# A change to a kernel

A Trainium2 kernel in raw Bass. Each change is traced through the code before it is run; then its result is given, and at the end why.

## The inputs

From the reference program:

~~~python
D_MODEL = 1024
BATCH = 1
SEQ = 512
DEPTH = 1
N_META = 16
EPS = 1e-6
ROPE_THETA = 10000.0
GLA_HEADS = 4
GLA_DK = 64
GLA_DV = 128
GLA_LOWRANK = 16
GLA_GATE_NORM = 16.0
GLA_CHUNK = 64
DSA_HEADS = 8
DSA_HD = 64
IDX_HEADS = 8
IDX_HD = 64
TOPK_MAX = 256
Q_BLOCK = 128
D_FF = 2816
GLA_WIDTH = GLA_HEADS * GLA_DV
DSA_WIDTH = DSA_HEADS * DSA_HD
MIX_WIDTH = GLA_WIDTH + DSA_WIDTH
IN_SIZES = (GLA_HEADS * GLA_DK, GLA_HEADS * GLA_DK, GLA_WIDTH, GLA_WIDTH, GLA_LOWRANK,
            DSA_WIDTH, DSA_WIDTH, DSA_WIDTH, IDX_HEADS * IDX_HD, IDX_HD, IDX_HEADS)
IN_COLS = sum(IN_SIZES)
kernel_name = "hymba_gla_dsa_macaron"
_drawn_inputs = setup_inputs
def setup_inputs(seed: int = 0) -> dict:
    key = jax.random.key(seed)
    ks = jax.random.split(key, 20)
    f32 = jnp.float32
    def w(k, shape, fan_in):
        return jax.random.normal(k, shape, f32) * (fan_in ** -0.5)
    def gain(k, shape):
        return 1.0 + 0.02 * jax.random.normal(k, shape, f32)
    return {
        "x": jax.random.normal(ks[0], (BATCH, SEQ, D_MODEL), f32),
        "meta_tokens": jax.random.normal(ks[1], (N_META, D_MODEL), f32),
        "ffn1_norm": gain(ks[2], (DEPTH, D_MODEL)),
        "ffn1_w_gate": w(ks[3], (DEPTH, D_MODEL, D_FF), D_MODEL),
        "ffn1_w_up": w(ks[4], (DEPTH, D_MODEL, D_FF), D_MODEL),
        "ffn1_w_down": w(ks[5], (DEPTH, D_FF, D_MODEL), D_FF),
        "mix_norm": gain(ks[6], (DEPTH, D_MODEL)),
        "w_in": w(ks[7], (DEPTH, D_MODEL, IN_COLS), D_MODEL),
        "gla_w_a2": w(ks[8], (DEPTH, GLA_LOWRANK, GLA_HEADS * GLA_DK), GLA_LOWRANK),
        "gla_b_a": 0.01 * jax.random.normal(ks[9], (DEPTH, GLA_HEADS * GLA_DK), f32),
        "gla_head_norm": gain(ks[10], (DEPTH, GLA_DV)),
        "w_out": w(ks[11], (DEPTH, MIX_WIDTH, D_MODEL), MIX_WIDTH),
        "ffn2_norm": gain(ks[12], (DEPTH, D_MODEL)),
        "ffn2_w_gate": w(ks[13], (DEPTH, D_MODEL, D_FF), D_MODEL),
        "ffn2_w_up": w(ks[14], (DEPTH, D_MODEL, D_FF), D_MODEL),
        "ffn2_w_down": w(ks[15], (DEPTH, D_FF, D_MODEL), D_FF),
        "final_norm": gain(ks[16], (D_MODEL,)),
    }
def setup_inputs(seed=0):
    import zlib
    import numpy as np
    out = dict(_drawn_inputs(seed))
    spreads = {}
    factors = {'ffn1_norm': 4.279,
     'mix_norm': 2.689,
     'gla_b_a': 8.0,
     'gla_head_norm': 6.431,
     'ffn2_norm': 7.825,
     'final_norm': 2.857}
    for name, (base, spread) in spreads.items():
        noise = np.random.default_rng([zlib.crc32(name.encode()), seed]).standard_normal(out[name].shape)
        drawn = base * np.exp(spread * noise) if base else spread * noise
        out[name] = __import__('jax').numpy.asarray(drawn.astype(out[name].dtype))
    for name, factor in factors.items():
        out[name] = (out[name] * factor).astype(out[name].dtype)
    return out
~~~

## The kernel

This version passes the check below. Parts that the changes do not touch are left out, as marked.

~~~python
import math
from contextlib import ExitStack
import concourse.bass as bass
from concourse import mybir
F32 = mybir.dt.float32
F32R = mybir.dt.float32r
U8 = mybir.dt.uint8
ALU = mybir.AluOpType
ACT = mybir.ActivationFunctionType
AX_X = mybir.AxisListType.X
P = 128
D = 1024
KT = D // P
META, SEQ = 16, 512
TOK = META + SEQ
# ... lines 16 to 22 left out
TOPK = min(256, SEQ // 4)
# ... lines 24 to 40 left out
KEYS = [(0, TOPK)] + [(TOPK + 100 * i, 100) for i in range((TOK - TOPK) // 100)]
BLK = [(META, TOPK - META)] + KEYS[1:]
SEEN = [s + n for s, n in BLK]
MASK_AT = [sum(SEEN[:b]) for b in range(len(BLK))]
NWIN = SEQ // P
WIN = [(META + P * w, P) for w in range(NWIN)] + [(0, META)]
FEED = [NWIN] + list(range(NWIN - 1))
LEVELS = [1, 2, 4, 8, 16, 32, 64]
NLV = len(LEVELS) + 1
RC_WIN = [0, 1, 2, 3, 9]
RC_BLK = [4, 5, 6, 7, 8]
# ... lines 52 to 58 left out
def tokens_of(norm):
    return slice(0, TOK) if norm < 2 else slice(META, TOK)
Q_PART = [(0, META, SEQ)]
IQ_PART = [(0, TOPK, TOK - TOPK)]
def parts_of(norm):
    return [(0, 0, HALF), (1, HALF, HALF)] if norm < 2 else [(0, META, SEQ)]
def as_parts(ap, norm):
    return halves(ap) if norm < 2 else ap
def build(nc, x, meta, ffn1, ffn2, mix_norm, w_in, w_a2, b_a, head_norm, w_out, final_norm,
          cos_t, sin_t, out):
    ctx = ExitStack()
    with ctx:
        def sb(name, shape, dt=F32, scope=ctx):
            return scope.enter_context(nc.sbuf_tensor(name, shape, dt))
        def sem(name):
            return ctx.enter_context(nc.semaphore(name))
        ps = ctx.enter_context(nc.psum_tensor("ps", [P, 8, 512], F32))
# ... lines 76 to 81 left out
        rstd = sb("rstd", [P, TOK])
# ... lines 83 to 85 left out
        ident = sb("ident", [P, P])
        ones = sb("ones", [P, P])
# ... lines 88 to 110 left out
        lvm = sb("lvm", [P, len(LEVELS), P], U8)
        small = sb("small", [P, 112])
        rcol = small[:, 0:10]
# ... lines 114 to 124 left out
        xb = sb("xb", [P, 2, TOK], F32, gla_scope)
# ... lines 126 to 137 left out
        og = dv[:, 0:NWIN, :]
        nba = small[:, 48:50]
        def at_win(w, t, e):
            c = ((e * NWIN + w) * 2 + t) * P
# ... lines 142 to 146 left out
        x_loaded = [sem(f"x_loaded{t}") for t in range(5)]
        const_loaded, mix_loaded = sem("const_loaded"), sem("mix_loaded")
        vecs_turned, vecs_kept = sem("vecs_turned"), sem("vecs_kept")
        c_zero, consts, lv_step = sem("c_zero"), sem("consts"), sem("lv_step")
        x_turned, x_kept = sem("x_turned"), sem("x_kept")
        h_done, sq_done, ss_zero, ss_done = sem("h_done"), sem("sq_done"), sem("ss_zero"), sem("ss_done")
        x_hi, x_lo = sem("x_hi"), sem("x_lo")
        norm_sum, var_done, inv_done, rstd_done = sem("norm_sum"), sem("var_done"), sem("inv_done"), sem("rstd_done")
        gate_scaled, up_scaled, silu_done = sem("gate_scaled"), sem("up_scaled"), sem("silu_done")
        a_prod, a_hi, a_lo = sem("a_prod"), sem("a_hi"), sem("a_lo")
        ikw_loaded = sem("ikw_loaded")
        tables_done, pj_kept = sem("tables_done"), sem("pj_kept")
        iw_scaled, ga_scaled = sem("iw_scaled"), sem("ga_scaled")
        swapped = [sem(f"swapped{i}") for i in range(13)]
        rope_sin, rope_cos, rope_done = sem("rope_sin"), sem("rope_cos"), sem("rope_done")
        iq_his, iq_los, iqs_stacked = sem("iq_his"), sem("iq_los"), sem("iqs_stacked")
# ... lines 163 to 168 stand in the diff
        z_done, gate_neg, gate_abs, gate_exp, gate_ln, gate_g, gate_cum = (
            sem("z_done"), sem("gate_neg"), sem("gate_abs"), sem("gate_exp"), sem("gate_ln"), sem("gate_g"),
            sem("gate_cum"))
        gqk_scaled, lv_diff, lv_exp, lv_x, lv_mm, at_done = (
            sem("gqk_scaled"), sem("lv_diff"), sem("lv_exp"), sem("lv_x"), sem("lv_mm"), sem("at_done"))
        kd_turned, kd_kept, s_mm, s_new, o_mm = (
            sem("kd_turned"), sem("kd_kept"), sem("s_mm"), sem("s_new"), sem("o_mm"))
        o_sq, o_sum, o_var, o_inv, o_rstd, gr_kept, gr_silu, m_hi, m_lo = (
            sem("o_sq"), sem("o_sum"), sem("o_var"), sem("o_inv"), sem("o_rstd"), sem("gr_kept"),
            sem("gr_silu"), sem("m_hi"), sem("m_lo"))
        gr_turned, gn_kept, o_turned = sem("gr_turned"), sem("gn_kept"), sem("o_turned")
        qk_done, lg_done, exp_done = sem("qk_done"), sem("lg_done"), sem("exp_done")
        p_turned, pt_dve, pt_act = sem("p_turned"), sem("pt_dve"), sem("pt_act")
        pv_done, sum_inv, o_scaled = sem("pv_done"), sem("sum_inv"), sem("o_scaled")
        r_spread, r_kept, tail_done, tail_min = sem("r_spread"), sem("r_kept"), sem("tail_done"), sem("tail_min")
        kd_ready, qe_ready, kd_diff, kd_exp, qe_exp, el_exp = (
# ... lines 185 to 198 left out
        def x_cols(n):
            t = n // 2
            return (META + t * P, P) if t < 4 else (0, META)
# ... lines 202 to 211 left out
        def keep_y(eng, half):
            eng.wait_ge(rstd_done, 4)
            for t in range(4):
                eng.wait_ge(y_turned, 4 * half + t + 1)
                src, dst = ps[:, 4 * half + t, :], xin[:, t, 512 * half:512 * half + 512]
                if half:
                    eng.activation(dst, src, ACT.Copy, scale=rout[:, t:t + 1]).then_inc(y_kept_act, 1)
                else:
                    eng.tensor_scalar(dst, src, rout[:, t:t + 1], None, ALU.mult).then_inc(y_kept, 1)
        def swap_r(sp, swap, n):
            sp.wait_ge(pj_kept, 5 + n + 1)
            if n < 4:
                sp.wait_ge(rope_done, 5)
            else:
                sp.wait_ge(q_roped, n - 3)
            c = META if n < 4 else 0
            swap(5 + n, pjb[:, n, c:], sw[:, n % 4, c:])
        V_BANKS = {M_GV: [4, 5, 6, 7, 2], M_DV: [0, 1, 2, 3, 4]}
        INDEX = [(b0 + c, hd) for b0 in (1, 3) for hd in range(HEADS) for c in range(2)]
# ... lines 231 to 237 stand in the diff
            return (t01 if g == 1 else xb if g % 2 else xa)[:, :, 0:SEQ]
        LV_DVE = 4
        def lv_bank(g):
            return 2 if g % 2 else 0
        kdt = pjb[:, 4:6, :].rearrange("p t n -> p (t n)")[:, 0:len(FEED) * 2 * P].rearrange(
            "p (j t n) -> p j t n", j=len(FEED), t=2)
        N_KD = META + (NWIN - 1) * P
        kdx = mask[:, MASK_AT[-1] + SEEN[-1] - 2 * N_KD:].rearrange("p (t n) -> p t n", t=2)
        S = mask[:, 0:NWIN * 2 * DV].rearrange("p (w t n) -> p w t n", w=NWIN, t=2)
        qe = ikga[:, :, 0:SEQ]
        gq_on, gk_on, gb_on = gq[:, :, META:TOK], gk[:, :, META:TOK], gb[:, :, META:TOK]
        o_square = [xa[:, 0, 0:SEQ], xa[:, 1, 0:SEQ]]
        o_ssq = small[:, 16:32].rearrange("p (w g) -> p w g", w=NWIN)
        o_r = small[:, 32:48].rearrange("p (w g) -> p w g", w=NWIN)
        def o_psum(w):
            return ps[:, 2 * (w % 2):2 * (w % 2) + 2, 0:2 * DV]
        def tokens(w):
            return slice(WIN[w][0], WIN[w][0] + P)
        def pe_mixer(pe, product, product_k, norm_product):
# ... lines 257 to 267 left out
            def v_unit(m0, q, blocks, between=None):
# ... lines 269 to 271 left out
                for b, (s, n) in enumerate(blocks):
# ... lines 273 to 276 left out
                    for k in range(2):
                        for c, (xx, ww) in enumerate(((xh, wh), (xl, wh), (xh, wl))):
# ... lines 279 to 282 left out
            def out_mm(n, k, dd, c):
# ... lines 284 to 289 left out
                return pe.matmul(ps[:, bank, :], ww[:, slot, k * 256 + dd * P:k * 256 + (dd + 1) * P],
                                 rr[:, tile, META:TOK], start=(starts and k == 0 and c == 0),
# ... lines 292 to 297 left out
                    for c in range(3):
                        mm = out_mm(n, k, dd, c)
                    if n >= 4 and k == 3 and dd == 0:
                        mm.then_inc(out_even, 1)
                if k == 3:
                    mm.then_inc(w_used, 1)
            def out_tiles(n):
                pe.wait_ge(w_split, H_OUT_U[n] + RING + 1)
                for dd in range(2):
                    for k in range(4):
                        for c in range(3):
                            mm = out_mm(n, k, dd, c)
                    if dd == 0:
                        mm.then_inc(out_even, 1)
                mm.then_inc(w_used, 1)
            pe.wait_ge(pj_kept, 4)
            v_unit(M_GV, 0, WIN)
            def turn_columns():
# ... lines 316 to 324 stand in the diff
                                      ident[64:64 + HEADS, 64:64 + HEADS])
                mm.then_inc(tok_turned, 1)
            v_unit(M_GV, 1, WIN, turn_columns)
            for q in range(2, 4):
                v_unit(M_GV, q, WIN)
            pe.wait_ge(iq_his, 8)
            pe.wait_ge(iqs_stacked, 8 * 16)
            pe.wait_ge(iks_stacked, 2 * 16)
            def dqk_step(k):
# ... lines 334 to 340 stand in the diff
            for n, (b, hd) in enumerate(INDEX):
                q = index_pair(n)
                if n == 0:
                    pe.wait_ge(v_kept, 1)
                elif n == 1:
# ... lines 346 to 352 stand in the diff
                    pe.wait_ge(relu_done, n - 2)
                s, w = BLK[b]
                for a, (k0, kn) in enumerate(key_parts(b)):
                    kn = max(kn, 256)
                    for part in range(2):
                        mm = pe.matmul(ps[0:w, 2 * q + a, 0:kn], iqs[:, hd, s:s + w], iks[:, part, k0:k0 + kn],
                                       start=(part == 0), stop=(part == 1))
                mm.then_inc(idx_done, 1)
                if n % 4 == 3:
                    dqk_step(n // 4)
            for t in range(2):
                q = 2 + t
                pe.wait_ge(relu_done, 31 + t)
                for a in range(2):
                    mm = pe.matmul(ps[:, 2 * q + a, 0:HALF], wa2[:, t, :], ga[0:N_GA, a * HALF:(a + 1) * HALF],
                                   start=True, stop=True)
                mm.then_inc(z_done, 1)
# ... lines 370 to 378 left out
            for q in range(4):
                v_unit(M_DV, q, KEYS)
# ... lines 381 to 410 left out
            def turn_probs(n, t):
# ... lines 412 to 415 left out
                for c in range(b + 1):
                    sc, wc = KEYS[c]
                    mm = pe.transpose(ps[0:wc, 4 + t % 2, c * w:(c + 1) * w], lg[0:w, n % 4, sc:sc + wc],
                                      ident[0:w, 0:w])
                mm.then_inc(p_turned, 1)
            def values(p):
# ... lines 422 to 433 left out
                for c in range(b + 1):
                    wc = KEYS[c][1]
# ... lines 436 to 440 left out
            def spread_sums(i, t):
# ... lines 442 to 444 left out
                for hd in range(HEADS):
                    e, j = HD * (hd % 2), hd // 2
                    mm = pe.matmul(ps[e:e + HD, 4 + t % 2, j * w:(j + 1) * w],
                                   rinv[i % 2][0:w, hd:hd + 1].broadcast_to([w, HD]), ident[0:w, 0:w],
# ... lines 449 to 484 left out
            def turn_kd(c):
# ... lines 486 to 488 left out
                for j in (2 * c, 2 * c + 1):
                    s, n = WIN[FEED[j]]
                    for t in range(2):
                        col = (2 * (j % 2) + t) * P
                        mm = pe.transpose(ps[0:n, 4 + c, col:col + P], kdx[:, t, s:s + n], ident[:, :])
                mm.then_inc(kd_turned, 1)
            def feed_states():
                pe.wait_ge(kd_kept, 3)
                for j, w in enumerate(FEED):
                    n = WIN[w][1]
# ... lines 499 to 504 left out
            def turn_gates(pair):
                if pair == 0:
                    pe.wait_ge(s_new, 1 + 2 * (NWIN - 1))
                else:
                    pe.wait_ge(gn_kept, 2)
                for w in range(NWIN):
                    for t in range(2):
                        c = (2 * (w % 2) + t) * P
                        mm = pe.transpose(ps[:, 4 + w // 2, c:c + P], gr[pair][:, t, tokens(w)], ident[:, :])
                mm.then_inc(gr_turned, 1)
            def level(g):
# ... lines 516 to 525 left out
                for w in range(NWIN):
                    for t in range(2):
                        for e in range(2):
# ... lines 529 to 533 left out
                            else:
                                x = lv_x_of(g)[rows, t, w * P:(w + 1) * P]
                                c = (2 * w + t) * 64
                                mm = pe.matmul(ps[:, lv_bank(g) + e, c:c + 64], x,
                                               x.rearrange("p (m a b) -> p m a b", a=2, b=LEVELS[g - 1])[:, :, 1, :],
# ... lines 539 to 580 left out
            def turn_outputs(w):
                pe.wait_ge(o_gated, GLA_HEADS * (w + 1))
                for hd in range(GLA_HEADS):
                    mm = pe.transpose(ps[:, 2 * (w % 2), hd * P:(hd + 1) * P], og[:, w, hd * DV:(hd + 1) * DV],
                                      ident[:, :])
# ... lines 586 to 606 left out
            for n in range(4, 8):
                if n == 4:
                    pe.wait_ge(g_lo, NWIN)
# ... lines 610 to 657 left out
            t = TURNS.index((True, n))
            eng.wait_ge(p_turned, n + 1)
            if n >= 3:
                eng.wait_ge(pv_done, n - 2)
            src, dst = ps[:, 4 + t % 2, 0:(b + 1) * w], pt[:, n % 3, 0:(b + 1) * w]
            if by_dve(n):
                eng.tensor_copy(dst, src).then_inc(pt_dve, 1)
            else:
                eng.activation(dst, src, ACT.Copy).then_inc(pt_act, 1)
        def act_mixer(act, hi, prep_hi, root):
            def keep_part(bank, dst, u, parts):
                ((_, t, n),) = parts
                act.wait_ge(w_used, u + RING + 1)
                act.activation(dst[:, t:t + n], ps[:, bank, 0:n], ACT.Copy).then_inc(pj_kept, 1)
            def keep(bank, dst, rows, u, i=None):
                act.wait_ge(w_used, at(i, 4, u + RING + 1))
# ... lines 674 to 680 stand in the diff
            for m in range(5):
                hi(U_MIX + m + 2)
                if m == 1:
                    root(1)
                if m < 4:
                    keep_part(2 * m, iq[:, m, :], U_MIX + m, IQ_PART)
                elif m == 4:
                    keep(0, ik[0:HD, :], HD, U_MIX + m)
            for m in range(4):
                act.wait_ge(rope_done, m + 1)
                for e in range(2):
                    rows = slice(HD * e, HD * (e + 1))
                    act.activation(iqs[rows, 2 * m + e, TOPK:TOK], iq[rows, m, TOPK:TOK], ACT.Copy).then_inc(iq_his, 1)
            hi(U_MIX + M_GV + 2)
            act.wait_ge(rope_done, 5)
            act.activation(iks[0:HD, 0, :], ik[0:HD, :], ACT.Copy).then_inc(ik_his, 1)
            for q in range(1, 4):
                hi(U_MIX + M_GV + q + 2)
            keep_v(gv[:, :, :], M_GV, WIN, RC_WIN, 2)
            for n, (b, hd) in enumerate(INDEX):
# ... lines 701 to 731 left out
            keep_v(dv[:, :, :], M_DV, KEYS, RC_BLK, 5)
# ... lines 733 to 761 left out
            for p in range(PAIRS):
                for n in (2 * p, 2 * p + 1):
# ... lines 764 to 769 left out
                    if n == 22:
                        act.wait_ge(gate_cum, 2 * len(WIN))
# ... lines 772 to 775 left out
                    if n == 27:
                        act.activation(elast[:, 0:2 * (NWIN - 1)].rearrange("p (t w) -> p t w", t=2),
                                       gb[:, :, META + P - 1:META + (NWIN - 1) * P:P], ACT.Exp,
# ... lines 779 to 788 left out
            def level_take(g):
                b = LEVELS[g - 1]
                act.wait_ge(lv_mm, g + 1)
                for m in range(P // (2 * b)):
                    rows = slice(2 * b * m, 2 * b * m + b)
                    src = ps[rows, lv_bank(g):lv_bank(g) + 2, :].rearrange("p e n -> p (e n)").rearrange(
                        "p (g m b) -> p g m b", g=4 * NWIN, b=b)
                    dst = AT[rows, 0:4 * NWIN * P].rearrange("p (g m a b) -> p g m a b", g=4 * NWIN, a=2, b=b)
                    last = act.activation(dst[:, :, m, 1, :], src[:, :, m, :], ACT.Copy)
                last.then_inc(at_act, 1)
            def kd_keep(c):
                act.wait_ge(kd_turned, c + 1)
                for j in (2 * c, 2 * c + 1):
                    if j % 2 and FEED[j - 1] != NWIN:
                        continue
                    n, cnt = WIN[FEED[j]][1], 1 if c == 0 else 2
                    act.activation(kdt[0:n, j:j + cnt, :, :].rearrange("p j t n -> p (j t n)"),
                                   ps[0:n, 4 + c, 2 * P * (j % 2):2 * P * (j % 2 + cnt)], ACT.Copy).then_inc(kd_kept, 1)
            def keep_gates(pair):
                act.wait_ge(gr_turned, pair + 1)
                for half in range(2):
                    dst = gr[pair][:, :, META + 2 * P * half:META + 2 * P * (half + 1)].rearrange(
# ... lines 811 to 828 left out
            for part in gr:
                act.activation(part[:, :, META:TOK], part[:, :, META:TOK], ACT.Silu).then_inc(gr_silu, 1)
# ... lines 831 to 855 left out
            square(3)
            root_o(3)
            gla_hi(2)
            hi(U_OUT + 6)
            gla_hi(3)
            hi(U_OUT + 7)
            for d in range(KT):
                if d in (1, 3):
                    hi(U_OUT + 8 + d // 2)
                prep_hi(2, d, H_OUT + d)
                if d >= 2:
                    act.wait_ge(ss_done, 2 * KT + d - 1)
                act.activation(t01[:, d % 2, META:TOK], h[:, d, META:TOK], ACT.Square).then_inc(sq2_done, 1)
        def dve_mixer(dve, prep, prep_lo):
            dve.wait_ge(rstd_done, 2)
            dve.wait_ge(mix_loaded, 48)
# ... lines 872 to 877 stand in the diff
                dve.tensor_tensor(x[0:rows, c:], x[0:rows, c:], cosr[0:rows, c:], ALU.mult).then_inc(rope_cos, 1)
                dve.wait_ge(rope_sin, n + 1)
                dve.wait_ge(rope_cos, n + 1)
                dve.tensor_tensor(x[0:rows, c:], x[0:rows, c:], s[0:rows, c:], ALU.add).then_inc(rope_done, 1)
            dve.tensor_scalar(nba, ba, -1.0, None, ALU.mult).then_inc(nba_done, 1)
            for m in range(4):
                rope(m, iq[:, m, :], sw[:, m, :], P, TOPK)
            dve.wait_ge(w_used, U_MIX + M_IKW + RING + 1)
            dve.scalar_tensor_tensor(out=halves(ga[64:64 + HEADS, :]), in0=ps[64:64 + HEADS, 0:2, 0:HALF],
                                     scalar=HEADS ** -0.5 * HD ** -0.5, in1=halves(rstd[64:64 + HEADS, :]),
                                     op0=ALU.mult, op1=ALU.mult).then_inc(iw_scaled, 1)
            dve.tensor_tensor(halves(ga[0:N_GA, :]), ps[G_COL:G_COL + N_GA, 0:2, 0:HALF],
                              halves(rstd[G_COL:G_COL + N_GA, :]),
# ... lines 891 to 902 stand in the diff
            for hd in range(HEADS):
                m, e = divmod(hd, 2)
                rows = slice(HD * e, HD * (e + 1))
                dve.wait_ge(iq_his, hd + 1)
                dve.tensor_tensor(iq_lo[rows, m, TOPK:TOK], iq[rows, m, TOPK:TOK],
                                  iqs[rows, hd, TOPK:TOK].bitcast(F32), ALU.subtract).then_inc(iq_los, 1)
            dve.wait_ge(w_used, U_MIX + M_GV + 3 + RING + 1)
            for b in range(2, len(WIN)):
                n = WIN[b][1]
                dve.tensor_scalar(gv[0:n, b, :], ps[0:n, V_BANKS[M_GV][b], :], rcol[0:n, RC_WIN[b]:RC_WIN[b] + 1], None,
                                  ALU.mult).then_inc(v_kept_dve, 1)
            for n, (b, hd) in enumerate(INDEX):
                w = BLK[b][1]
                sc = mask[0:w, MASK_AT[b]:MASK_AT[b] + SEEN[b]]
                weight = iwt[0:w, 8 * (b - 1) + hd:8 * (b - 1) + hd + 1]
                r = relu_buf[n % 3][0:w, 0:SEEN[b]]
                dve.wait_ge(relu_done, n + 1)
                if hd == 0:
                    dve.tensor_scalar(sc, r, weight, None, ALU.mult).then_inc(acc_done, 1)
                else:
                    dve.wait_ge(acc_done, n - 1)
                    dve.scalar_tensor_tensor(out=sc, in0=r, scalar=weight, in1=sc, op0=ALU.mult,
                                             op1=ALU.add).then_inc(acc_done, 1)
            dve.wait_ge(acc_done, 32)
            for b in range(len(BLK)):
                s, w = BLK[b]
                own = mask[0:w, MASK_AT[b] + s:MASK_AT[b] + s + w]
                if b == 0:
                    dve.memset(mask[0:w, MASK_AT[0]:MASK_AT[0] + META], 0.0).then_inc(tri_done, 1)
                    dve.tensor_copy(own, tri[0:w, 0:w]).then_inc(mask_done, 1)
                else:
                    dve.tensor_tensor(own, own, tri[0:w, 0:w], ALU.add).then_inc(tri_done, 1)
            dve.wait_ge(tri_done, 5)
            rounds = TOPK // 8
# ... lines 937 to 951 left out
            def select_end(pair):
                for c, top, sc in blocks(pair):
                    dve.wait_ge(top_taken, 2 * (pair + 1) * rounds + c + 1)
                    dve.tensor_scalar(sc, sc, TAKEN * 0.5, NEG, ALU.is_gt, ALU.mult).then_inc(mask_done, 1)
# ... lines 956 to 961 left out
            dve.wait_ge(lv_step, 5 * len(LEVELS))
            def masked(n):
# ... lines 964 to 969 left out
                if m < SEEN[b]:
                    first = stat[0:w, 4 + n % 4:5 + n % 4]
                    dve.wait_ge(tail_done, 2)
                    dve.tensor_tensor_reduce(out=lg[0:w, n % 4, m:SEEN[b]], in0=ps[0:w, TAIL_BANK, tail_cols(hd)],
                                             in1=mask[0:w, MASK_AT[b] + m:MASK_AT[b] + SEEN[b]], scale=-HD ** -0.5,
                                             scalar=3.0e38, op0=ALU.add, op1=ALU.min,
                                             accum_out=first).then_inc(tail_min, 1)
                    dve.wait_ge(tail_min, n + 1)
                dve.tensor_tensor_reduce(out=lg[0:w, n % 4, 0:m], in0=ps[0:w, qk_bank(n), 0:m],
                                         in1=mask[0:w, MASK_AT[b]:MASK_AT[b] + m], scale=-HD ** -0.5,
                                         scalar=first, op0=ALU.add, op1=ALU.min,
# ... lines 981 to 987 left out
            def scale_out(i):
# ... lines 989 to 991 left out
                dve.tensor_tensor(ospread[:, 0:4 * w], ps[:, pv_bank(i), 0:4 * w], ospread[:, 0:4 * w],
                                  ALU.mult).then_inc(o_scaled, 1)
# ... lines 994 to 998 left out
            def keep_fill(m):
                unit = M_GQK + m
                dve.wait_ge(w_used, U_MIX + unit + RING + 1)
                if m in (2, 3):
                    dve.tensor_tensor(halves(pja[:, 4 + m, :]), ps[:, 0:2, 0:HALF], halves(rstd[:, :]),
                                      ALU.mult).then_inc(gqk_scaled, 1)
                else:
                    bank = [0, 1, 0, 0, 0, 1, 6, 7][m]
                    dst = pja[:, 4 + m, :] if m < 4 else gr[(m - 4) // 2][:, m % 2, :]
                    dve.scalar_tensor_tensor(out=dst[:, META:TOK], in0=ps[:, bank, :], scalar=DK ** -0.5 if m < 2 else 1.0,
                                             in1=rstd[:, META:TOK], op0=ALU.mult,
                                             op1=ALU.mult).then_inc(gqk_scaled if m < 4 else gr_kept, 1)
            def gate_work(n):
                if n == 1:
                    dve.wait_ge(gate_ln, 1)
                    dve.wait_ge(gate_neg, 2)
                    dve.tensor_tensor(t01[:, :, :], t01[:, :, :], gb[:, :, :], ALU.add).then_inc(gate_g, 1)
                elif 2 <= n < 2 + 2 * len(WIN):
                    t, (s, w) = (n - 2) // len(WIN), WIN[(n - 2) % len(WIN)]
                    dve.wait_ge(gate_g, 1)
                    dve.tensor_tensor_scan(gb[:, t, s:s + w], ones[:, 0:w], t01[:, t, s:s + w], 0.0, ALU.mult,
                                           ALU.add).then_inc(gate_cum, 1)
                elif n in (12, 14):
                    dve.wait_ge(gate_cum, 2 * len(WIN))
                    level_diff(1, n // 14)
                elif n == 18:
                    dve.tensor_tensor(kdx[:, :, 0:META], gb[:, :, META - 1:META].broadcast_to([P, 2, META]), gb[:, :, 0:META],
                                      ALU.subtract).then_inc(kd_diff, 1)
                elif n == 20:
                    b4 = gb[:, :, META:N_KD].rearrange("p t (w n) -> p t w n", n=P)
                    x4 = kdx[:, :, META:N_KD].rearrange("p t (w n) -> p t w n", n=P)
                    dve.tensor_tensor(x4, b4[:, :, :, P - 1:P].broadcast_to([P, 2, NWIN - 1, P]), b4,
                                      ALU.subtract).then_inc(kd_diff, 1)
                elif n == 28:
                    dve.wait_ge(kd_exp, 1)
                    dve.wait_ge(gqk_scaled, 4)
                    dve.tensor_tensor(kdx, kdx, gk[:, :, 0:N_KD], ALU.mult).then_inc(kd_ready, 1)
                elif n in (30, 34):
                    level_x(1, n // 34)
                elif n == 36:
                    dve.wait_ge(qe_exp, 1)
                    dve.tensor_tensor(qe, qe, gq_on, ALU.mult).then_inc(qe_ready, 1)
            def level_diff(g, a):
# ... lines 1042 to 1044 left out
                s = LEVELS[g - 1]
                ref = b5[:, :, :, 0, s - 1:s].broadcast_to([P, 2, b5.shape[2], s])
# ... lines 1047 to 1050 left out
            def level_x(g, a):
# ... lines 1052 to 1054 left out
                dve.tensor_tensor(x5, x5, other, ALU.mult).then_inc(lv_x, 1)
# ... lines 1056 to 1079 left out
            def level_take(g):
                dve.wait_ge(lv_mm, g + 1)
                n16 = 4 * NWIN
                if g == 0:
                    src = ps[:, 0:4, :].rearrange("p e n -> p (e n)").rearrange("p (g n) -> p g n", n=P)
                    sel = ident[:, :].unsqueeze(1).broadcast_to([P, n16, P])
                    dve.tensor_tensor(AT[:, 0:n16 * P].rearrange("p (g n) -> p g n", n=P), src, sel,
                                      ALU.mult).then_inc(at_done, 1)
                else:
                    b = LEVELS[g - 1]
# ... lines 1090 to 1099 left out
                    sel = sel.unsqueeze(1).broadcast_to([P, n16] + list(sel.shape[1:]))
                    dve.copy_predicated(dst, sel, src).then_inc(at_done, 1)
            def states():
# ... lines 1103 to 1105 left out
                for w in range(1, NWIN):
                    dve.wait_ge(s_new, 2 * w - 1)
                    for t in range(2):
                        c = (2 * (w % 2) + t) * P
                        col = t * (NWIN - 1) + w - 1
                        dve.scalar_tensor_tensor(out=S[:, w, t, :], in0=S[:, w - 1, t, :], scalar=elast[:, col:col + 1],
                                                 in1=ps[:, 4 + w // 2, c:c + DV], op0=ALU.mult,
                                                 op1=ALU.add).then_inc(s_new, 1)
# ... lines 1114 to 1128 left out
            def add_early(d):
                dve.wait_ge(w_used, U_OUT + (d - 4) // 2 + RING + 1)
                part = h[:, d, META:TOK]
                dve.tensor_tensor(part, ps[:, EARLY_BANK[d], :], part, ALU.add).then_inc(h_early, 1)
            def mean_square(w):
                dve.wait_ge(o_sq, w + 1)
                dve.tensor_reduce(o_ssq[:, w, :], o_square[w % 2].rearrange("p (g n) -> p g n", n=DV), AX_X,
                                  ALU.add).then_inc(o_sum, 1)
                dve.wait_ge(o_sum, w + 1)
                dve.tensor_scalar(o_r[:, w, :], o_ssq[:, w, :], 1.0 / DV, EPS, ALU.mult, ALU.add).then_inc(o_var, 1)
                dve.wait_ge(o_var, w + 1)
                dve.reciprocal(o_r[:, w, :], o_r[:, w, :]).then_inc(o_inv, 1)
            def gate_out(w):
                dve.wait_ge(o_rstd, w + 1)
                for hd in range(GLA_HEADS):
                    t, e = divmod(hd, 2)
                    dve.scalar_tensor_tensor(out=og[:, w, hd * DV:(hd + 1) * DV], in0=o_psum(w)[:, e, t * DV:(t + 1) * DV],
                                             scalar=o_r[:, w, 2 * e + t:2 * e + t + 1], in1=gr[t][:, e, tokens(w)],
                                             op0=ALU.mult, op1=ALU.mult).then_inc(o_gated, 1)
            def gla_lo(w):
                dve.wait_ge(g_hi, w + 1)
                dve.scalar_tensor_tensor(out=al[:, 4:8, tokens(w)], in0=ps[:, 2 * (w % 2), :].rearrange(
                    "p (j n) -> p j n", j=4), scalar=hn, in1=ah[:, 4:8, tokens(w)].bitcast(F32), op0=ALU.mult,
# ... lines 1152 to 1172 left out
            def add_out(d):
# ... lines 1174 to 1179 left out
                part = h[:, d, META:TOK]
                dve.tensor_tensor(part, ps[:, OUT_BANK[d], :], part, ALU.add).then_inc(h_done, 1)
            def add_square(d):
                dve.wait_ge(sq2_done, d + 1)
                dve.wait_ge(ss_done, 2 * KT + d)
                dve.tensor_tensor(ss[:, META:TOK], ss[:, META:TOK], t01[:, d % 2, META:TOK], ALU.add).then_inc(ss_done, 1)
# ... lines 1186 to 1196 left out
        def _(sp):
            def load(u, src, dst_view, i=None):
                slot = u % RING
                sp.wait_ge(w_split, at(i, RING, u + 1))
                sp.dma_start(dst_view(raw[:, slot, :]), src).then_inc(w_in_slot[slot], 16)
            def cols(n=P):
                return lambda s: s.rearrange("p (k n) -> p k n", k=KT)[:, :, 0:n]
            def load_x(t):
                sp.dma_start(xin[:, t, :], x[t * P:(t + 1) * P, :]).then_inc(x_loaded[t], 16)
            load_x(0)
            load_x(1)
            sp.dma_start(xin[0:META, 4, :], meta).then_inc(x_loaded[4], 16)
            for n, g in enumerate([ffn1[0], mix_norm, ffn2[0], final_norm]):
                sp.dma_start(vec_rows[KT * n:KT * (n + 1), :], g.rearrange("(k p) -> k p", p=P)).then_inc(const_loaded, 16)
            sp.dma_start(vec_rows[4 * KT:4 * KT + 2, :], b_a.rearrange("(k p) -> k p", p=P)).then_inc(const_loaded, 16)
            sp.dma_start(vec_rows[4 * KT + 2:4 * KT + 3, :], head_norm.rearrange("(k p) -> k p", p=P)).then_inc(const_loaded, 16)
            load_x(2)
            load_x(3)
            def ffn_loads(weights, u0):
# ... lines 1216 to 1220 left out
                for f0, cnt in GROUPS:
                    with sp.Fori(0, cnt // 2) as i:
# ... lines 1223 to 1226 left out
                    u += 2 * cnt
                    with sp.Fori(0, KT // RING) as i:
                        for j in range(RING):
                            c = (i * RING + j) * P
                            load(u + j, down_v[:, f0:f0 + cnt, bass.ds(c, P)],
                                 lambda s: s.rearrange("p (k n) -> p k n", k=KT)[:, 0:cnt, :], i)
                    u += KT
            ffn_loads(ffn1, U_FFN1)
            win_v = w_in.rearrange("(k p) n -> p k n", p=P)
            def load_mix(m):
                u = U_MIX + m
                if m < M_IKW:
                    load(u, win_v[:, :, C_IQ + m * P:C_IQ + (m + 1) * P], cols())
                elif m == M_IKW:
                    slot = u % RING
                    sp.wait_ge(w_split, u + 1)
                    for c, src, n in ((0, C_IK, N_IKW), (G_COL, C_GA, N_GA)):
                        dst = raw[:, slot, :].rearrange("p (k n) -> p k n", k=KT)[:, :, c:c + n]
                        sp.dma_start(dst, win_v[:, :, src:src + n]).then_inc(ikw_loaded if c == 0 else w_in_slot[slot], 16)
                elif M_DQK <= m < M_DV or m >= M_GQK:
                    c = (C_DQK + (m - M_DQK) * P if m < M_DV else C_GQK + (m - M_GQK) * P if m < M_GR
                         else C_GR + (m - M_GR) * P)
                    load(u, win_v[:, :, c:c + P], cols())
                else:
                    c, q = (C_GV, m - M_GV) if m < M_DQK else (C_DV, m - M_DV)
                    load(u, win_v[:, 2 * q:2 * q + 2, c:c + 512], lambda s: s.rearrange("p (k n) -> p k n", k=2))
            def swap(n, tile, dst, rows=P):
                for a in range(0, rows, 32):
                    b = a ^ 32
                    sp.dma_start(dst[a:a + 32, :], tile[b:b + 32, :]).then_inc(swapped[n], 16)
            for m in range(5):
                load_mix(m)
            sp.wait_ge(h_done, H_OUT)
            for dst, src in ((cosr, cos_t), (sinr, sin_t)):
                sp.dma_start(dst[:, :], src).then_inc(mix_loaded, 16)
            sp.dma_start(wa2[:, :, :], w_a2.rearrange("k (t n) -> k t n", n=P)).then_inc(mix_loaded, 16)
            load_mix(5)
            for m in range(5):
                sp.wait_ge(pj_kept, m + 1)
                if m < 4:
                    swap(m, iq[:, m, TOPK:TOK], sw[:, m, TOPK:TOK])
                else:
                    sp.wait_ge(rope_done, 1)
                    swap(m, ik[:, :], sw[:, 0, :], HD)
                load_mix(6 + m)
            sp.wait_ge(rope_done, 5)
            sp.wait_ge(ik_his, 1)
            sp.dma_start(iks[HD:2 * HD, 0, :].bitcast(F32), iks[0:HD, 0, :].bitcast(F32)).then_inc(iks_stacked, 16)
            sp.wait_ge(ik_los, 1)
            sp.dma_start(iks[HD:2 * HD, 1, :].bitcast(F32), iks[0:HD, 1, :].bitcast(F32)).then_inc(iks_stacked, 16)
            for hd in range(HEADS):
                m, e = divmod(hd, 2)
                sp.wait_ge(iq_los, hd + 1)
                sp.dma_start(iqs[HD * (1 - e):HD * (2 - e), hd, TOPK:TOK].bitcast(F32),
                             iq_lo[HD * e:HD * (e + 1), m, TOPK:TOK].bitcast(F32)).then_inc(iqs_stacked, 16)
            for m in range(11, MIX_UNITS):
                load_mix(m)
                if M_DQK <= m - 5 < M_DV:
                    swap_r(sp, swap, m - 5 - M_DQK)
            out_v = w_out.rearrange("(k p) d -> p k d", p=P)
            for n, (k0, pair) in enumerate(OUT_HALVES):
# ... lines 1288 to 1290 left out
            for t in range(SEQ // P):
                sp.wait_ge(y_kept, t + 1)
                sp.wait_ge(y_kept_act, t + 1)
                sp.dma_start(out[t * P:(t + 1) * P, :], xin[:, t, :]).then_inc(stored, 16)
            sp.wait_ge(stored, 16 * (SEQ // P))
        @block.gpsimd
        def _(pool):
            pool.sem_inc(w_split, RING)
            pool.memset(ident[:, :], 0.0).then_inc(c_zero, 1)
            pool.memset(ones[:, :], 1.0).then_inc(consts, 1)
            pool.wait_ge(c_zero, 1)
            pool.affine_select(out=ident[:, :], in_=ident[:, :], compare_op=ALU.not_equal, fill=1.0, base=0,
                               pattern=[[-1, P]], channel_multiplier=1).then_inc(consts, 1)
# ... lines 1304 to 1318 left out
            pool.affine_select(out=tri[:, :], in_=tri[:, :], compare_op=ALU.is_ge, fill=NEG, base=0,
                               pattern=[[-1, P]], channel_multiplier=1).then_inc(consts, 1)
            steps = 0
            for n, s in enumerate(LEVELS):
                lo(1 + n)
                scratch = xb[:, 0, 0:P]
                blk = scratch.rearrange("p (m a b) -> p m a b", a=2, b=s)
                if n:
                    pool.wait_ge(lv_step, steps)
                pool.memset(scratch, 0.0).then_inc(lv_step, 1)
                steps += 1
                pool.wait_ge(lv_step, steps)
                pool.memset(blk[:, :, 1, :], 1.0).then_inc(lv_step, 1)
                steps += 1
                pool.wait_ge(lv_step, steps)
                pool.affine_select(out=blk[:, :, 1, :], in_=blk[:, :, 1, :], compare_op=ALU.is_ge, fill=0.0,
                                   base=0, pattern=[[-2 * s, P // (2 * s)], [0, s]],
                                   channel_multiplier=1).then_inc(lv_step, 1)
                steps += 1
                pool.wait_ge(lv_step, steps)
                pool.affine_select(out=blk[:, :, 1, :], in_=blk[:, :, 1, :], compare_op=ALU.is_ge, fill=0.0,
                                   base=s - 1, pattern=[[2 * s, P // (2 * s)], [0, s]],
                                   channel_multiplier=-1).then_inc(lv_step, 1)
                steps += 1
                pool.wait_ge(lv_step, steps)
                pool.tensor_copy(lvm[:, n, :], scratch).then_inc(lv_step, 1)
                steps += 1
            run(1 + len(LEVELS), U_MIX + 6 - 1 - len(LEVELS))
# ... lines 1347 to 1350 left out
            for n in range(8):
                lo(U_MIX + M_DQK + 3 + n)
                pool.wait_ge(swapped[5 + n], 64)
                c = META if n < 4 else 0
                s, r = sw[:, n % 4, c:], pjb[:, n, c:]
                pool.tensor_tensor(s, s, sinr[:, c:], ALU.mult).then_inc(q_sin, 1)
                pool.tensor_tensor(r, r, cosr[:, c:], ALU.mult).then_inc(q_cos, 1)
                pool.wait_ge(q_sin, n + 1)
                pool.wait_ge(q_cos, n + 1)
                pool.tensor_tensor(r, r, s, ALU.add).then_inc(q_roped, 1)
# ... lines 1361 to 1372 left out
        def _(act):
# ... lines 1374 to 1386 left out
            def root(norm):
                act.wait_ge(inv_done, norm + 1)
                part = rstd[:, tokens_of(norm)]
                act.activation(part, part, ACT.Sqrt).then_inc(rstd_done, 1)
            def ffn(u0, number, norm):
# ... lines 1392 to 1395 left out
                for f0, cnt in GROUPS:
# ... lines 1397 to 1411 left out
                    with act.Fori(0, cnt // 2 - first) as i:
                        body(i, first)
                    u += 2 * cnt
# ... lines 1415 to 1444 left out
            act.activation(rout, rout, ACT.Sqrt).then_inc(rstd_done, 1)
            keep_y(act, 1)
        @block.vector
        def _(dve):
# ... lines 1449 to 1453 left out
            def prep(norm, d, h_count):
# ... lines 1455 to 1463 left out
                dve.tensor_tensor(t1[:, tk], h[:, d, tk], h[:, d, tk], ALU.mult).then_inc(sq_done, 1)
                dve.wait_ge(sq_done, n + 1)
                dve.wait_ge(ss_zero, norm + 1)
                dve.tensor_tensor(ss[:, tk], ss[:, tk], t1[:, tk], ALU.add).then_inc(ss_done, 1)
            def prep_lo(norm, d):
# ... lines 1469 to 1471 left out
                dve.scalar_tensor_tensor(out=xl[:, d, tk], in0=h[:, d, tk], scalar=gains[:, norm, d:d + 1],
                                         in1=xh[:, d, tk].bitcast(F32), op0=ALU.mult,
                                         op1=ALU.subtract).then_inc(x_lo, 1)
            def invert(norm):
                dve.wait_ge(norm_sum, norm + 1)
                part = rstd[:, tokens_of(norm)]
                dve.tensor_scalar(as_parts(part, norm), psum_parts(6, norm), 1.0 / D, EPS, ALU.mult,
                                  ALU.add).then_inc(var_done, 1)
                dve.wait_ge(var_done, norm + 1)
                dve.reciprocal(part, part).then_inc(inv_done, 1)
            def ffn(u0, number, norm):
# ... lines 1483 to 1486 left out
                dve.wait_ge(rstd_done, norm + 1)
                for f0, cnt in GROUPS:
                    with dve.Fori(0, cnt // 2) as i:
                        for j in range(2):
# ... lines 1491 to 1494 left out
                            dve.tensor_tensor(as_parts(t0[:, tk], norm), psum_parts(bank, norm), as_parts(rstd[:, tk], norm),
                                              ALU.mult).then_inc(gate_scaled, 1)
                            dve.wait_ge(w_used, at(i, 4, u + 2 * j + 1 + RING + 1))
                            dve.wait_ge(a_lo, ONE + at(i, 2, F))
                            dve.tensor_tensor(as_parts(t1[:, tk], norm), psum_parts(bank + 2, norm),
                                              as_parts(rstd[:, tk], norm), ALU.mult).then_inc(up_scaled, 1)
                            dve.wait_ge(silu_done, at(i, 2, F + 1))
                            dve.wait_ge(up_scaled, at(i, 2, F + 3))
                            dve.tensor_tensor(t1[:, tk], t0[:, tk], t1[:, tk], ALU.mult).then_inc(a_prod, 1)
# ... lines 1504 to 1508 left out
                    u += 2 * cnt
                    last = f0 == GROUPS[-1][0]
                    for d in range(KT):
# ... lines 1512 to 1514 left out
                        dve.scalar_tensor_tensor(out=as_parts(h[:, d, tk], norm), in0=psum_parts(bank, norm), scalar=0.5,
                                                 in1=as_parts(h[:, d, tk], norm), op0=ALU.mult, op1=ALU.add).then_inc(h_done, 1)
# ... lines 1517 to 1534 left out
            for d in range(KT):
# ... lines 1536 to 1539 left out
                dve.tensor_tensor(ss[:, :], ss[:, :], t01[:, 1 - d % 2, :], ALU.add).then_inc(ss_done, 1)
# ... lines 1541 to 1548 left out
            dve.tensor_scalar(rout, ps[:, 7, 0:4], 1.0 / D, EPS, ALU.mult, ALU.add).then_inc(var_done, 1)
# ... lines 1550 to 1553 left out
        def _(pe):
# ... lines 1555 to 1563 left out
            def product_k(slot, bank, m, rh, rl, k, kts, tile, norm, parts=None):
                for n, (w, r) in enumerate(((wh, rh), (wh, rl), (wl, rh))):
# ... lines 1566 to 1570 left out
            def norm_product(norm):
                pe.wait_ge(ss_done, KT * (norm + 1))
                for a, t, width in parts_of(norm):
                    mm = pe.matmul(ps[:, 6 + a, 0:width], ones[:, :], ss[:, t:t + width], start=True,
                                   stop=True)
                mm.then_inc(norm_sum, 1)
            def ffn(u0, number, norm):
# ... lines 1578 to 1581 left out
                for f0, cnt in GROUPS:
# ... lines 1583 to 1600 left out
                    with pe.Fori(0, cnt // 2 - first) as i:
                        body(i, first)
                    u += 2 * cnt
# ... lines 1604 to 1606 left out
                    with pe.Fori(0, KT // 4) as i:
                        for j in range(4):
                            pe.wait_ge(up_scaled, F + cnt + (1 if j == 0 else 2))
                            pe.wait_ge(h_done, at(i, 4, hd + j - 3))
                            product(u + j, 2 * j, P, ah, al, cnt, i, a_ready if j == 0 else None, norm=norm)
                    u += KT
                    hd += KT
            pe.wait_ge(consts, 2)
            for n in range(10):
                t, half = n // 2, n % 2
                w = x_cols(n)[1]
                if n == 4:
                    pe.wait_ge(const_loaded, 96)
                    pe.transpose(ps[:, 7, 0:4 * KT + 3], vec_rows[:, :],
                                 ident[0:4 * KT + 3, 0:4 * KT + 3]).then_inc(vecs_turned, 1)
# ... lines 1622 to 1627 left out
                for k in range(4):
                    c = (4 * half + k) * P
                    mm = pe.transpose(ps[:, n % 8, k * w:(k + 1) * w], xin[0:w, t, c:c + P], ident[0:w, 0:w])
# ... lines 1631 to 1635 left out
            for n in range(8):
                half, t = divmod(n, 4)
                tokens = slice(META + t * P, META + (t + 1) * P)
                if n == 4:
                    pe.wait_ge(ss_done, 4 * KT)
                    for c in range(4):
                        mm = pe.matmul(ps[:, 7, c:c + 1], ss[:, META + c * P:META + (c + 1) * P], ones[:, 0:1],
# ... lines 1643 to 1647 left out
                for k in range(4):
                    mm = pe.transpose(ps[:, n, k * P:(k + 1) * P], h[:, 4 * half + k, tokens], ident[:, :])
# ... lines 1650 to 1680 left out
~~~

## The check

Each version is built for the chip and then run in the instruction-level simulator with its race detector on. The run must end, and the outputs must be finite and agree with the reference within bounds. A version can fail by a data race, a semaphore race, a deadlock, NaN or inf, wrong values, a read of memory that it has not written, or a refusal by the build. The simulator fills memory that was never written with NaN and refuses most reads of bytes that still belong to an earlier tile.

## Change 1, to the kernel above

~~~diff
--- before.py
+++ after.py
@@ -163,6 +163,7 @@
         ik_his, ik_los, iks_stacked = sem("ik_his"), sem("ik_los"), sem("iks_stacked")
         v_kept_dve = sem("v_kept_dve")
         tok_turned, tok_kept, v_kept = sem("tok_turned"), sem("tok_kept"), sem("v_kept")
+        rcol_prod, rcol_done = sem("rcol_prod"), sem("rcol_done")
         idx_done, relu_done, acc_done = sem("idx_done"), sem("relu_done"), sem("acc_done")
         top_found, top_taken, mask_done = sem("top_found"), sem("top_taken"), sem("mask_done")
         q_sin, q_cos, q_roped = sem("q_sin"), sem("q_cos"), sem("q_roped")
@@ -231,7 +232,6 @@
         def index_pair(n):
             return (2, 3, 1)[n % 3]
         relu_buf = [gb[:, 0, :], gb[:, 1, :], xb[:, 1, :]]
-        RC = [(RC_WIN[w], s, n) for w, (s, n) in enumerate(WIN)] + [(RC_BLK[b], s, n) for b, (s, n) in enumerate(KEYS)]
         def lv_ap(ap, g):
             return ap.rearrange("p t (m a b) -> p t m a b", a=2, b=LEVELS[g - 1])
         def lv_x_of(g):
@@ -316,9 +316,6 @@
                 pe.wait_ge(pj_kept, 5)
                 pe.wait_ge(iw_scaled, 1)
                 pe.wait_ge(ga_scaled, 1)
-                pe.wait_ge(rstd_done, 2)
-                for c, s, n in RC:
-                    pe.matmul(ps[0:n, 3, c:c + 1], rstd[0:1, s:s + n], ones[0:1, 0:1], start=True, stop=True)
                 for b in range(1, len(BLK)):
                     s, n = BLK[b]
                     mm = pe.transpose(ps[0:n, 1, 8 * b:8 * b + 8], ga[64:64 + HEADS, s:s + n],
@@ -334,7 +331,7 @@
                 u = U_MIX + M_DQK
                 if k == 0:
                     pe.wait_ge(w_split, u + RING + 1)
-                    pe.wait_ge(tok_kept, 4)
+                    pe.wait_ge(tok_kept, 1)
                 mm = product_k(u % RING, 0, P, xh, xl, k, KT, k, 1, Q_PART)
                 if k == KT - 1:
                     mm.then_inc(w_used, 1)
@@ -346,7 +343,7 @@
                     pe.wait_ge(v_kept_dve, 1)
                 elif n == 2:
                     pe.wait_ge(v_kept_dve, 3)
-                    pe.wait_ge(tok_kept, 4)
+                    pe.wait_ge(tok_kept, 1)
                 else:
                     if n == 3:
                         pe.wait_ge(v_kept, 2)
@@ -674,7 +671,7 @@
                 act.activation(halves(dst), ps[0:rows, bank:bank + 2, 0:HALF], ACT.Copy).then_inc(pj_kept, 1)
             def keep_v(dst, m0, blocks, cols, first):
                 act.wait_ge(w_used, U_MIX + m0 + 3 + RING + 1)
-                act.wait_ge(tok_kept, 4)
+                act.wait_ge(rcol_done, 4)
                 for b, (s, n) in enumerate(blocks[0:first]):
                     src, to = ps[0:n, V_BANKS[m0][b], :], dst[0:n, b]
                     act.activation(to, src, ACT.Copy, scale=rcol[0:n, cols[b]:cols[b] + 1]).then_inc(v_kept, 1)
@@ -872,6 +869,18 @@
             dve.tensor_tensor(cosr, cosr, rstd[:, :], ALU.mult).then_inc(tables_done, 1)
             dve.tensor_tensor(sinr, sinr, rstd[:, :], ALU.mult).then_inc(tables_done, 1)
             dve.wait_ge(tables_done, 2)
+            dve.wait_ge(consts, 3)
+            dve.wait_ge(lv_step, 5 * len(LEVELS))
+            at_c = 0
+            for n_done, (c0, s, n, cnt) in enumerate(((0, META, P, NWIN), (4, 0, TOPK, 1), (5, TOPK, 100, 4),
+                                                      (9, 0, META, 1))):
+                part = xb[0:n, :, :].rearrange("p t n -> p (t n)")[:, at_c:at_c + cnt * n].rearrange(
+                    "p (c n) -> p c n", n=n)
+                dve.tensor_tensor(part, rstd[0:n, s:s + cnt * n].rearrange("p (c n) -> p c n", n=n),
+                                  ident[0:n, 0:n].unsqueeze(1).broadcast_to([n, cnt, n]), ALU.mult).then_inc(rcol_prod, 1)
+                dve.wait_ge(rcol_prod, n_done + 1)
+                dve.tensor_reduce(rcol[0:n, c0:c0 + cnt], part, AX_X, ALU.add).then_inc(rcol_done, 1)
+                at_c += cnt * n
             def rope(n, x, s, rows, c):
                 dve.wait_ge(swapped[n], 64 if rows == P else 32)
                 dve.tensor_tensor(s[0:rows, c:], s[0:rows, c:], sinr[0:rows, c:], ALU.mult).then_inc(rope_sin, 1)
@@ -891,12 +900,9 @@
                               ALU.mult).then_inc(ga_scaled, 1)
             rope(4, ik, sw[:, 0, :], HD, 0)
             dve.wait_ge(tok_turned, 1)
-            dve.tensor_copy(rcol[:, 0:5], ps[:, 3, 0:5]).then_inc(tok_kept, 1)
-            dve.tensor_copy(rcol[0:100, 5:9], ps[0:100, 3, 5:9]).then_inc(tok_kept, 1)
-            dve.tensor_copy(rcol[0:WIN[-1][1], 9:10], ps[0:WIN[-1][1], 3, 9:10]).then_inc(tok_kept, 1)
             dve.tensor_copy(iwt[0:100, :], ps[0:100, 1, 8:40]).then_inc(tok_kept, 1)
-            dve.wait_ge(tok_kept, 4)
-            dve.wait_ge(consts, 3)
+            dve.wait_ge(tok_kept, 1)
+            dve.wait_ge(rcol_done, 4)
             dve.wait_ge(ik_his, 1)
             dve.tensor_tensor(iks[0:HD, 1, :], ik[0:HD, :], iks[0:HD, 0, :].bitcast(F32),
                               ALU.subtract).then_inc(ik_los, 1)
~~~

### Trace

1. The diff, hunk by hunk.
- Semaphores `rcol_prod` and `rcol_done` are added.
- The list `RC` goes.
- On PE, `turn_columns` loses `wait_ge(rstd_done, 2)` and the ten matmuls into bank 3, columns 0 to 9.
- `dqk_step` at k=0 and the index loop at n=2 wait for `tok_kept` 1, was 4.
- `keep_v` on ScalarE waits for `rcol_done` 4 instead of `tok_kept` 4.
- The vector mixer gains waits on `consts` 3 and `lv_step` 35, then four multiply and reduce pairs through `xb` into `rcol`.
- The three `rcol` copies from bank 3 go; the waits become `tok_kept` 1 and `rcol_done` 4, and the later `consts` wait moves up.

2. Do the constants in the new tuple agree with the blocks? TOPK = min(256, 128) = 128, and TOK = 528. KEYS is (0,128), (128,100), (228,100), (328,100), (428,100). WIN is (16,128), (144,128), (272,128), (400,128), (0,16). RC_WIN = 0,1,2,3,9 and RC_BLK = 4..8. The tuple gives columns 0-3 from start 16 in steps of 128, column 4 from 0 with 128, columns 5-8 from 128 in steps of 100, and column 9 from 0 with 16. All ten match the removed `RC`.

3. Does the scratch fit? One partition of `xb` holds 2*528 = 1056 elements. Trip 0 takes 0..512, trip 1 512..640, trip 2 640..1040, trip 3 1040..1056. The end is exact, nothing runs past, and no two trips overlap. The `rstd` slices end at 16+512 = 528, 128, 128+400 = 528 and 16, all inside TOK.

4. Is the value right? The old form turned row 0 of `rstd` into a column. The new one needs partition p to hold `rstd` at token s+c*n+p, which holds if every partition has the whole row. `norm_product` multiplies with `ones[:, :]` as stationary operand, so each of the 128 output partitions gets the same sum, and `invert` and `root` work on all partitions. `ident[0:n, 0:n]` repeated over c leaves one nonzero per row. Adding zeros to it in fp32 changes nothing, and `rstd` is finite. Reduction over X leaves [n, cnt], the shape of `rcol[0:n, c0:c0+cnt]`. The values agree.

5. Are the operands legal? All are fp32 in SBUF and all start at partition 0, so the warning about two SBUF inputs in different quadrants does not apply. The dim-0 step stays one row, since slicing and merging t and n keep the partition dim separate. A broadcast of `ident` through `unsqueeze(1)` also occurs in `level_take`. The build finds nothing here.

6. Are the inputs ready? `rstd` follows `dve.wait_ge(rstd_done, 2)` at the head of the mixer, incremented by `root(1)` on ScalarE. `ident` follows `consts` 3: the printed increments are ones, ident and tri, all on Pool, and the removed code relied on the same count for `tri`. That count still precedes the `tri` reads in the mask part, because the wait now sits earlier on the same queue.

7. Does Pool's use of `xb[:, 0, 0:P]` collide with trip 0? Pool's sequence is five increments per level, with the last `tensor_copy(lvm[:, n, :], scratch)` reading the scratch. Seven levels give 35, and `dve.wait_ge(lv_step, 5 * len(LEVELS))` asks for exactly 35. Each increment but the last is waited for by the next instruction, so 35 means the last copy is complete.

8. Can that wait hang? The level loop is interleaved with `lo(1 + n)` for n = 0..6, units at the start of the first FFN. The following `run(1 + len(LEVELS), ...)` goes on with later units, up to the first six of the mixer. So the 35 increments happen long before `rstd_done` 2, with no dependence on the mixer's VectorE work. No cycle forms.

9. Same-engine hazards: the Trainium skill's Vector page says the drain does not make a read after write safe, so each pair needs a wait. Trip 0: multiply gives `rcol_prod` 1, wait 1, reduce, `rcol_done` 1. Trip 2: product 3, wait 3, `rcol_done` 3. Trip 3: 4 and 4. Each reduce reads only its own trip's bytes, and the next multiply writes others. The later VectorE reads of `rcol` as scalar in the `gv` loop stand behind `dve.wait_ge(rcol_done, 4)`.

10. Who reads `rcol` on ScalarE? `keep_v` for M_GV reads columns 0 and 1; for M_DV it reads 4 to 8. Both follow `act.wait_ge(rcol_done, 4)`. The rows cover the use: 128 rows in columns 0 to 4, 100 in 5 to 8, 16 in 9. No unwritten row is touched.

11. Does a later writer of `xb` overtake the reduces? `relu_buf[2]` is `xb[:, 1, :]`, flat 528..1056, written at n=2 on ScalarE. That queue passed `rcol_done` 4 in `keep_v(gv...)` first, and all four reduces are complete at that value. Level work in `xb` is later still.

12. What did the removed `tok_kept` 3 protect? On PE, only reads of bank 3, which no longer exist. At n=2, q=1 writes bank 2, with b=1 and SEEN 228. Its former content, window 4 of GV, is kept before `v_kept_dve` 3. Bank 3 is reached by this pair only for a second key part, and no reader from this phase is left there. `dqk_step(0)` writes bank 0, whose earlier readers raised `pj_kept` 5, `iw_scaled` and `ga_scaled`, which PE waited for. Bank 1 holds the transposes, read by the `iwt` copy, whose increment is `tok_kept` 1. That is now the only printed increment, so 1 can be met by nothing else.

13. Does ScalarE run ahead where it used to be held by `tok_kept`? Its `keep_v` reads banks 4 and 5 while VectorE may read bank 1: different banks. Index work waits for `iks_stacked` 32, which needs `ik_los`, behind `tok_kept` 1 on VectorE. The weight `iwt` is read on VectorE after that wait.

14. PE lost `rstd_done` 2, but no `rstd` read remains in `turn_columns`, and `iw_scaled` follows it on VectorE.

15. Could early writes hit an alias? `small[:, 0:10]` and `xb` are now written before the rope of `iq`. The allocations in lines 114 to 124 and 126 to 137 are left out, so a view sharing those bytes cannot be excluded. `xb` is live in the first FFN as Pool's scratch and again beside `iqs`, `iks` and `sw` in the index phase. Likewise a left-out `tok_kept` 4 or use of `RC` would hang or break the build; no printed line shows one.

16. Weighing: no printed fault remains. The riskiest new access is the first multiply into `xb` over Pool's scratch, closed by `dve.wait_ge(lv_step, 5 * len(LEVELS))`. Next is the ScalarE relu into `xb[:, 1, :]`, closed by `act.wait_ge(rcol_done, 4)`. The forecast is a pass, with unseen aliases of `xb` as the remaining risk.

Verdict before the run: it passes the check (chance of passing: 85 in 100).

### Result

The version passed the check. It also gave the right result on a Trainium2 chip.

## Why change 1 passed

A near version was refused by the build:

~~~text
ValueError: Your last dimension for small ap.ap=[[1, 1], [112, 128]] isn't contiguous! This results in O(n) DMAs for 1 element each. Fix or silence with `dma_start(..., allow_slow_non_contiguous=True)` or `with nc.allow_non_contiguous_dma(reason=...)`, which add [1, 1] padding
  line 1678, in kernel: build(nc, a["x"], a["meta_tokens"],
  line 1190, in build: @block.sync
  line 1266, in _: load_columns(0, META, P, NWIN)
  line 1249, in load_columns: sp.dma_start(rcol[0:n, c0 + c:c0 + c + 1].unsqueeze(0),
~~~

From that version to this one (the hunks that bear on the fault; one other is left out):

~~~diff
--- before.py
+++ after.py
@@ -164,5 +164,5 @@
         v_kept_dve = sem("v_kept_dve")
         tok_turned, tok_kept, v_kept = sem("tok_turned"), sem("tok_kept"), sem("v_kept")
-        rcol_loaded = sem("rcol_loaded")
+        rcol_prod, rcol_done = sem("rcol_prod"), sem("rcol_done")
         idx_done, relu_done, acc_done = sem("idx_done"), sem("relu_done"), sem("acc_done")
         top_found, top_taken, mask_done = sem("top_found"), sem("top_taken"), sem("mask_done")
@@ -671,5 +672,5 @@
             def keep_v(dst, m0, blocks, cols, first):
                 act.wait_ge(w_used, U_MIX + m0 + 3 + RING + 1)
-                act.wait_ge(rcol_loaded, 160)
+                act.wait_ge(rcol_done, 4)
                 for b, (s, n) in enumerate(blocks[0:first]):
                     src, to = ps[0:n, V_BANKS[m0][b], :], dst[0:n, b]
@@ -869,4 +870,16 @@
             dve.tensor_tensor(sinr, sinr, rstd[:, :], ALU.mult).then_inc(tables_done, 1)
             dve.wait_ge(tables_done, 2)
+            dve.wait_ge(consts, 3)
+            dve.wait_ge(lv_step, 5 * len(LEVELS))
+            at_c = 0
+            for n_done, (c0, s, n, cnt) in enumerate(((0, META, P, NWIN), (4, 0, TOPK, 1), (5, TOPK, 100, 4),
+                                                      (9, 0, META, 1))):
+                part = xb[0:n, :, :].rearrange("p t n -> p (t n)")[:, at_c:at_c + cnt * n].rearrange(
+                    "p (c n) -> p c n", n=n)
+                dve.tensor_tensor(part, rstd[0:n, s:s + cnt * n].rearrange("p (c n) -> p c n", n=n),
+                                  ident[0:n, 0:n].unsqueeze(1).broadcast_to([n, cnt, n]), ALU.mult).then_inc(rcol_prod, 1)
+                dve.wait_ge(rcol_prod, n_done + 1)
+                dve.tensor_reduce(rcol[0:n, c0:c0 + cnt], part, AX_X, ALU.add).then_inc(rcol_done, 1)
+                at_c += cnt * n
             def rope(n, x, s, rows, c):
                 dve.wait_ge(swapped[n], 64 if rows == P else 32)
@@ -890,6 +903,5 @@
             dve.tensor_copy(iwt[0:100, :], ps[0:100, 1, 8:40]).then_inc(tok_kept, 1)
             dve.wait_ge(tok_kept, 1)
-            dve.wait_ge(rcol_loaded, 160)
-            dve.wait_ge(consts, 3)
+            dve.wait_ge(rcol_done, 4)
             dve.wait_ge(ik_his, 1)
             dve.tensor_tensor(iks[0:HD, 1, :], ik[0:HD, :], iks[0:HD, 0, :].bitcast(F32),
@@ -1245,8 +1257,4 @@
                     c, q = (C_GV, m - M_GV) if m < M_DQK else (C_DV, m - M_DV)
                     load(u, win_v[:, 2 * q:2 * q + 2, c:c + 512], lambda s: s.rearrange("p (k n) -> p k n", k=2))
-            def load_columns(c0, s, n, cnt):
-                for c in range(cnt):
-                    sp.dma_start(rcol[0:n, c0 + c:c0 + c + 1].unsqueeze(0),
-                                 rstd[0:1, s + c * n:s + (c + 1) * n].unsqueeze(2)).then_inc(rcol_loaded, 16)
             def swap(n, tile, dst, rows=P):
                 for a in range(0, rows, 32):
@@ -1262,10 +1270,4 @@
             for m in range(5):
                 sp.wait_ge(pj_kept, m + 1)
-                if m == 2:
-                    sp.wait_ge(rstd_done, 2)
-                    load_columns(0, META, P, NWIN)
-                    load_columns(4, 0, TOPK, 1)
-                    load_columns(5, TOPK, 100, 4)
-                    load_columns(9, 0, META, 1)
                 if m < 4:
                     swap(m, iq[:, m, TOPK:TOK], sw[:, m, TOPK:TOK])
~~~

The removed matmuls moved row 0 of `rstd` into the columns of `rcol`. The new code needs each partition p to hold `rstd` at its own tokens, s + c*n + p, already. It does: `norm_product` multiplies by `ones[:, :]`, so all 128 output partitions hold the same sum. The product with `ident[0:n, 0:n]`, reduced over X, leaves `rstd` at s + c*n + p.

It could most easily have broken in the scratch. Pool builds its masks in `xb[:, 0, 0:P]`, and trip 0 writes the same bytes. `dve.wait_ge(lv_step, 5 * len(LEVELS))` asks for 35, the count after the last `tensor_copy(lvm[:, n, :], scratch)`. Each reduce waits on its own `rcol_prod`, and `act.wait_ge(rcol_done, 4)` holds both the scaled copies and the later relu into `xb[:, 1, :]`.

The near version filled `rcol` by DMA. Its message names `[[1, 1], [112, 128]]`: the destination column of `small`, 112 elements per row and 128 partitions, with the added leading 1, so the partitions became the last dimension. In raw Bass the builder refuses such a non-contiguous last dimension, which would move one element at a time, when it is not explicitly allowed; that rule comes from the message. Here the transfer is VectorE arithmetic, so no such DMA exists. The semaphore orders of the near version were not run.

The trace in hindsight. The forecast was right. Steps 4 and 7 decided it: the replicated `rstd` and the count of 35. Recounted: 7*5 = 35; 512 + 128 + 400 + 16 = 1056 = 2*528.

Step 10 holds as well: the rows written, 128 in columns 0 to 4, 100 in 5 to 8 and 16 in 9, cover every printed read. 

Step 8 rests partly on the left-out bodies of `lo` and `run`, and step 15 on left-out allocations and uses. The pass settles the doubts about a leftover `RC`, a leftover wait for `tok_kept` 4 and a hang on `lv_step`; an alias of `xb` harmful in this run is excluded too.

To carry over. When a matmul that turns a row into a column is replaced by an identity mask and a reduce, check that every partition already holds the row, and that the borrowed scratch is free at the exact semaphore count.
